# A change to a kernel

A Trainium2 kernel in raw Bass. Each change is traced through the code before it is run; then its result is given, and at the end why.

## The inputs

From the reference program:

~~~python
D_MODEL = 1024
BATCH = 1
SEQ = 256
DEPTH = 2
MLA_HEADS = 8
MLA_NOPE = 64
MLA_ROPE = 32
MLA_V = 64
Q_LORA = 384
KV_LORA = 256
ROPE_BASE = 10000.0
DSA_HEADS = 8
DSA_DIM = 64
IDX_HEADS = 8
IDX_DIM = 32
TOPK_MAX = 256
D_MIX = MLA_HEADS * MLA_V + DSA_HEADS * DSA_DIM
N_EXPERTS = 16
N_GROUPS = 4
EXPERTS_PER_GROUP = N_EXPERTS // N_GROUPS
TOP_K_EXPERTS = 2
GROUP_SCORE_K = 2
D_FF_EXPERT = 512
ALPHA = (2.0 * DEPTH) ** 0.25
BETA = (8.0 * DEPTH) ** -0.25
Q_BLOCK = 128
LN_EPS = 1e-5
RMS_EPS = 1e-6
SPLIT_SIZES = (Q_LORA, KV_LORA, MLA_ROPE, DSA_HEADS * DSA_DIM, DSA_DIM, DSA_DIM,
               IDX_HEADS * IDX_DIM, IDX_DIM, IDX_HEADS)
SPLIT_POINTS = tuple(int(v) for v in np.cumsum(SPLIT_SIZES)[:-1])
IN_COLS = int(sum(SPLIT_SIZES))
DSA_V_START = int(sum(SPLIT_SIZES[:5]))
N_A_LAYERS = DEPTH // 2
N_B_LAYERS = DEPTH - N_A_LAYERS
HG_HEADS = 8
HG_DIM = D_MODEL // HG_HEADS
HG_CHUNK = 32
SW_Q_HEADS = 16
SW_KV_HEADS = 4
SW_WINDOW = 128
REL_BUCKETS = 32
def setup_inputs(seed=0):
    out = dict(first_inputs(seed))
    for name, value in second_inputs(seed + 1).items():
        if name != "x":
            out[name + "_2"] = value
    return out
def setup_inputs(seed=0):
    import zlib
    import numpy as np
    out = dict(_drawn_inputs(seed))
    spreads = {}
    factors = {'q_norm_g': 8.0,
     'kv_norm_g': 8.0,
     'router_bias': 3.987,
     'hgrn_lb_logits_2': 4.801,
     'hgrn_gnorm_w_2': 30.892,
     'swa_sinks_2': 24.175,
     'rel_bias_2': 4.093,
     'ffn_conv_b_2': 8.0}
    for name, (base, spread) in spreads.items():
        noise = np.random.default_rng([zlib.crc32(name.encode()), seed]).standard_normal(out[name].shape)
        drawn = base * np.exp(spread * noise) if base else spread * noise
        out[name] = __import__('jax').numpy.asarray(drawn.astype(out[name].dtype))
    for name, factor in factors.items():
        out[name] = (out[name] * factor).astype(out[name].dtype)
    return out
~~~

## The kernel

This version passes the check below. Parts that the changes do not touch are left out, as marked.

~~~python
from contextlib import ExitStack
import numpy as np
import concourse.bass as bass
from concourse import mybir
from concourse.alu_op_type import AluOpType as ALU
F32 = mybir.dt.float32
F32R = mybir.dt.float32r
I32 = mybir.dt.int32
U32 = mybir.dt.uint32
ACT = mybir.ActivationFunctionType
AX = mybir.AxisListType
P = 128
T = 256
NT = T // P
D = 1024
KD = D // P
DEPTH = 2
ALPHA = (2.0 * DEPTH) ** 0.25
LN_EPS, RMS_EPS = 1e-5, 1e-6
NEG = -1.0e30
PICKED = -3.0e38
Q_LORA, KV_LORA, ROPE, HEADS, HD, IDX_HEADS, IDX_DIM = 384, 256, 32, 8, 64, 8, 32
NOPE = 64
QK = NOPE + ROPE
# ... lines 25 to 37 left out
KEYS = [P * (t + 1) for t in range(NT)]
K0 = [0, P]
NK = sum(KEYS)
SLOPES = [2.0 ** (-8.0 * (h + 1) / HEADS) for h in range(HEADS)]
E, GROUPS, EPG, FF = 16, 4, 4, 512
CAP = 64
# ... lines 44 to 47 left out
SWQ, SWKV, SWD = 16, 4, 64
# ... lines 49 to 52 left out
STEPS = FFN // 256
# ... lines 54 to 60 left out
        self.place, self.before, self.step, self.turns = place, before, 0, 1
class Ring:
    def __init__(self, size):
        self.size, self.count, self.at = size, [0] * size, 0
        self.open = None
    def take(self, place=None):
        if place is None:
            place = self.at % self.size
# ... lines 69 to 83 left out
def const_arrays():
# ... lines 85 to 89 left out
    ident = np.eye(P, dtype=np.float32)
    before = np.triu(np.ones((P, P), np.float32), 1)
    q = np.arange(P)
    causal = np.zeros((P, NK), np.float32)
    for i in range(NT):
        s = np.arange(KEYS[i])
# ... lines 96 to 102 stand in the diff
    rep[HD:, 1] = rep[:HD, 1]
    pos = np.tile(np.arange(CAP, dtype=np.float32), (P, 1))
    eidx = np.tile(np.arange(E, dtype=np.float32), (P, 1))
    gidx = np.tile(np.repeat(np.arange(GROUPS, dtype=np.float32), EPG), (P, 1))
    s, tt = np.arange(P)[:, None], np.arange(P)[None, :]
# ... lines 108 to 126 left out
def plan():
    ring, banks = Ring(NSLOT), Ring(8)
    W, J, freed, order = {}, {}, {}, []
# ... lines 130 to 133 left out
    def job(*name, bank=None):
        J[name] = banks.take(bank)
# ... lines 136 to 138 left out
        for n, by in (("f1", "ikdk"), ("f2", "ikdk"), ("c", "c"), ("iq", "iq"), ("a", "a"), ("b", "b"), ("d", "d"),
                      ("e", "e"), ("qup0", "q10"), ("qup1", "q11"), ("uk", "kn3"), ("uv", "v1")):
# ... lines 141 to 171 left out
    ring.size, ring.at = RAW_SLOTS, 0
# ... lines 173 to 214 left out
def plan_ffn(load, job, ring, banks, order, l):
# ... lines 216 to 230 left out
    for c in range(2):
        job(l, f"U2{c}", bank=c)
    for i in range(GC // 2):
        load((l, f"Fw{i}"), ("down_used", (l - 2) * (GC // 2 - 1) + i + 1, 0) if i < GC // 2 - 1 else (l, "z11"))
    for n, b in (("00", 4), ("01", 5), ("10", 6), ("11", 7)):
        job(l, "z" + n, bank=b)
# ... lines 237 to 249 stand in the diff
            job(l, y + n)
    for n in ("00", "01", "10", "11"):
        job(l, y + "xT" + n)
def build(nc, io, out):
    W, J, freed, order = plan()
    with ExitStack() as ctx:
        def sb(name, shape, dt=F32):
            return ctx.enter_context(nc.sbuf_tensor(name, shape, dt))
        sems = {}
        def sem(name):
            if name not in sems:
                sems[name] = ctx.enter_context(nc.semaphore(name))
            return sems[name]
# ... lines 263 to 265 left out
        bank = [ctx.enter_context(nc.psum_tensor(f"bank{b}", [P, 512], F32)) for b in range(8)]
# ... lines 267 to 277 left out
        ident = sb("ident", [P, P])
# ... lines 279 to 281 left out
        causal, negdist, before = tables[:, 0:NK], tables[:, NK:2 * NK], tables[:, 2 * NK:2 * NK + P]
# ... lines 283 to 288 left out
        ln_mv = sb("ln_mv", [P, NT, 2])
        ln_std = sb("ln_std", [P, NT])
# ... lines 291 to 296 stand in the diff
        eidx = sb("eidx", [P, E])
        gidx = sb("gidx", [P, E])
# ... lines 299 to 315 left out
        sinks = sb("sinks", [P, 2, SWQ])
        sinkexp = sb("sinkexp", [P, SWQ, NT])
        ARENA = 17450
        arena = sb("arena", [P, ARENA])
        def carve(spec):
            got, at = {}, 0
            for name, *shape in spec:
                n = int(np.prod(shape))
                v = arena[:, at:at + n]
                if len(shape) == 2:
                    v = v.rearrange("p (a b) -> p a b", a=shape[0])
                elif len(shape) == 3:
                    v = v.rearrange("p (a b c) -> p a b c", a=shape[0], b=shape[1])
                got[name] = v
                at += n
            assert at <= ARENA, (at, spec)
            return got
# ... lines 333 to 340 stand in the diff
        C = carve([("Qt", HG_HEADS, T), ("Kt", HG_HEADS, T), ("SX", HG_HEADS, P), ("SA", HG_HEADS, NT * P), ("Pd", HG_HEADS, T), ("Sd", HG_HEADS, T),
                   ("Q", HG_HEADS, T), ("K", HG_HEADS, T), ("V", NT, D)])
        C["mixT"] = C["Qt"]
        C["O"] = C["Q"].rearrange("p h t -> p (h t)").rearrange("p (t n) -> p t n", t=NT)
# ... lines 345 to 353 stand in the diff
            v = u.before + more
            return v if i is None or u.step == 0 else v + i * u.step
        def loaded(eng, name, i=None):
            u = W[name]
            v = 16 * (u.before + 1)
            eng.wait_ge(slot_full[u.place], v if i is None else v + i * (16 * u.step))
            return u
        def reuse(pe, name, i=None):
            u = J[name]
            if u.before > 0:
                pe.wait_ge(bank_free[u.place], at(u, i))
            return bank[u.place]
        def done(ins, name):
            ins.then_inc(bank_full[J[name].place], 1)
        def produced(eng, name, i=None):
            eng.wait_ge(bank_full[J[name].place], at(J[name], i, 1))
            return bank[J[name].place]
        def drained(ins, name):
            ins.then_inc(bank_free[J[name].place], 1)
        def evacuated(eng, name, i=None):
            eng.wait_ge(bank_free[J[name].place], at(J[name], i, 1))
        class Chain:
            def __init__(self, eng, name):
                self.eng, self.sem, self.n, self.base = eng, sem(name), 0, None
            def __call__(self, ins):
                self.n += 1
                ins.then_inc(self.sem, 1)
                self.eng.wait_ge(self.sem, self.n if self.base is None else self.base + self.n)
# ... lines 382 to 388 left out
            return w[:, :, :, :].rearrange("p a k n -> p (a k n)")
        def rows_name(n):
# ... lines 391 to 396 stand in the diff
            cols = {"f1": (C_DK, C_IQ), "f2": (C_IK, IN_COLS), "iq": (C_IQ, C_IK), "a": (0, 256), "b": (256, 512),
                    "c": (512, C_DQ), "d": (C_DQ, C_DQ + 256), "e": (C_DQ + 256, C_DK)}
            if l >= DEPTH:
# ... lines 400 to 494 left out
        def _(pool):
            pool.memset(ones[:, :], 1.0).then_inc(sem("pool_set"), 1)
# ... lines 497 to 502 stand in the diff
                pool.dma_start(ln_gb[:, 0, :], g.unsqueeze(0).to_broadcast([P, D])).then_inc(sem("ln_rows"), 16)
                pool.dma_start(ln_gb[:, 1, :], b.unsqueeze(0).to_broadcast([P, D])).then_inc(sem("ln_rows"), 16)
            pool.memset(gscore[:, :, :], NEG).then_inc(sem("pool_set2"), 1)
            pool.dma_start(router[:, :, :], io["router_w"].rearrange("(k p) n -> p k n", p=P)).then_inc(sem("router_in"), 16)
            pool.dma_start(rbias[:, :], io["router_bias"].unsqueeze(0).to_broadcast([P, E])).then_inc(sem("router_in"), 16)
# ... lines 508 to 516 stand in the diff
            pool.dma_start(sinks[:, 0, :], io["swa_sinks_2"].to_broadcast([P, SWQ])).then_inc(sem("sinks_in"), 16)
            pool.wait_ge(sem("ln_done"), 8)
# ... lines 519 to 534 left out
            pool.dma_start(F["band"], io["c_band"]).then_inc(sem("band_in"), 16)
            pool.dma_start(F["rel"][0:NBUCKET, :], io["rel_bias_2"]).then_inc(sem("rel_in"), 16)
            pool.dma_start(F["pick"][0:NBUCKET, :], io["c_pick"]).then_inc(sem("rel_in"), 16)
            def conv_rows(l):
                pool.dma_start(F["cw_rows"][0:88, 0, :], io["ffn_conv_w_2"][l].rearrange("k n -> (k n)").rearrange("(r p) -> r p", p=P)[0:88, :]).then_inc(sem("cw_in"), 16)
                pool.dma_start(F["cw_rows"][0:44, 1, :], io["ffn_conv_w_2"][l].rearrange("k n -> (k n)").rearrange("(r p) -> r p", p=P)[88:132, :]).then_inc(sem("cw_in"), 16)
                pool.dma_start(F["cw_rows"][44:88, 1, :], io["ffn_conv_b_2"][l].rearrange("(r p) -> r p", p=P)).then_inc(sem("cw_in"), 16)
# ... lines 542 to 544 left out
            pool.dma_start(skew, F["bias"].rearrange("p h n -> p (h n)")).then_inc(sem("skew_out"), 16)
            pool.wait_ge(sem("skew_out"), 16)
            for t, o in ((0, P), (1, 0)):
                src = bass.AP(skew.tensor, P - 1 + o, [[SWQ * NK - 1, P], [NK, SWQ], [1, KEYS[t]]])
                pool.dma_start(F["bias"][:, :, K0[t]:K0[t] + KEYS[t]], src).then_inc(sem("skew_in"), 16)
            pool.wait_ge(sem("skew_in"), 32)
            pool.wait_ge(sem("band_in"), 16)
# ... lines 552 to 557 stand in the diff
            link = Chain(act, "act_chain")
            act.dma_start(rep[:, :, :], io["c_rep"]).then_inc(sem("rep_in"), 16)
            for l in range(DEPTH):
# ... lines 561 to 563 left out
            act.dma_start(negdist, io["c_negdist"]).then_inc(sem("masks_in"), 16)
            act.dma_start(rope_cs[:, :, :], io["c_rope"].rearrange("t p n -> p t n")).then_inc(sem("masks_in"), 16)
            act.dma_start(before, io["c_before"]).then_inc(sem("masks_in"), 16)
            def copy(dst, src):
                return nc.scalar.activation(dst, src, ACT.Copy)
            def transposed(l, y):
                for t in range(NT):
                    for g in range(2):
                        b = produced(act, (l, f"{y}xT{t}{g}"))
                        drained(copy(xT[:, 4 * g:4 * g + 4, P * t:P * (t + 1)],
                                     b[:, :].rearrange("p (c n) -> p c n", c=4)), (l, f"{y}xT{t}{g}"))
            def split_slot(l, name, n):
                raw = slot(loaded(act, (l, name)), KD, 256)
                for ab in range(2):
                    copy(w_high[n % 2][:, ab, :, :], raw[:, :, P * ab:P * (ab + 1)]).then_inc(sem("high_ready"), 1)
            def transposed_split(l, y, whole=False):
                for t in range(NT):
                    for g in range(2):
                        b = produced(act, (l, f"{y}xT{t}{g}"))
                        if whole:
                            copy(xT[:, 4 * g:4 * g + 4, P * t:P * (t + 1)], b[:, :].rearrange("p (c n) -> p c n", c=4))
                        copy(x_high[:, 4 * g:4 * g + 4, P * t:P * (t + 1)], b[:, :].rearrange("p (c n) -> p c n", c=4)).then_inc(sem("x_high_ready"), 1)
            def norm_std(k):
# ... lines 587 to 617 stand in the diff
                copy(A["ikdk"][64:64 + ROPE, 0, :], b[64:64 + ROPE, 0:T])
                drained(copy(A["ikdk"][:, 1, :], b[:, T:2 * T]), (l, "ikdk"))
                b = produced(act, (l, "iq"))
                drained(copy(A["iqT"], b[:, :].rearrange("p (c n) -> p c n", c=2)), (l, "iq"))
# ... lines 622 to 627 left out
                drained(copy(A["ikdkT"], b[:, :].rearrange("p (c n) -> p c n", c=2)), (l, "rep"))
# ... lines 629 to 639 left out
                for h in range(IDX_HEADS):
# ... lines 641 to 643 left out
                    drained(nc.scalar.activation(A["relu"][:, h % 2, :], b[:, 0:NK], ACT.Relu, scale=IDX_DIM ** -0.5), (l, f"idx{h}"))
# ... lines 645 to 648 left out
                b = produced(act, (l, "ms"))
                nc.scalar.activation(A["rstd"][:, 0, :], b[:, 0:T], ACT.Sqrt, bias=eps[:, 1:2], scale=1.0 / Q_LORA)
# ... lines 651 to 657 stand in the diff
                        drained(copy(A["q_tok"][:, t, 384 * h:384 * (h + 1)], b[:, 0:384]), (l, f"q{t}{h}"))
                for j in range(4):
                    b = produced(act, (l, f"kn{j}"))
                    drained(copy(A["kT"][0:NOPE, 2 * j:2 * j + 2, :], b[0:NOPE, :].rearrange("p (c n) -> p c n", c=2)), (l, f"kn{j}"))
                for t in range(NT):
                    b = produced(act, (l, f"v{t}"))
                    drained(copy(A["v_tok"][:, t, :], b[:, :]), (l, f"v{t}"))
# ... lines 665 to 671 stand in the diff
                def tokens(i):
                    for g in range(2):
                        b = produced(act, (l, f"G{g}"), i)
                        drained(copy(B["xe"][:, 4 * g:4 * g + 4, :], b[:, :].rearrange("p (c n) -> p c n", c=4)), (l, f"G{g}"))
                def pair(i, last=False):
# ... lines 677 to 681 left out
                    drained(copy(B["actT"], b[:, :].rearrange("p (c n) -> p c n", c=MF)), (l, "A"))
                    for g in range(2):
                        b = produced(act, (l, f"Y{g}"), i)
                        drained(copy(B["y"][:, 512 * g:512 * (g + 1)], b[:, :]), (l, f"Y{g}"))
                tokens(0)
                for q in range(4):
                    b = produced(act, (l, f"sgT{q}"))
                    drained(copy(B["sgT"][:, 2 * q:2 * q + 2, :], b[:, :].rearrange("p (c n) -> p c n", c=2)), (l, f"sgT{q}"))
# ... lines 690 to 692 left out
            def overflow(l):
                n_rounds = more_rounds(act, l)
                with act.If(n_rounds > 0):
                    with act.Fori(0, n_rounds) as r:
                        with act.Fori(0, PAIRS) as p:
# ... lines 698 to 701 left out
                            copy(B["sgp"], bank[6][:, 0:T]).then_inc(over(l, "act"), 1)
                            act.wait_ge(over(l, "pe"), 5 * n + 2)
                            nc.scalar.activation(B["silu"], bank[2][:, :], ACT.Silu).then_inc(over(l, "act"), 1)
                            act.wait_ge(over(l, "pe"), 5 * n + 3)
                            copy(B["actT"], bank[4][:, :].rearrange("p (c n) -> p c n", c=MF)).then_inc(over(l, "act"), 1)
                            act.wait_ge(over(l, "pe"), 5 * n + 4)
# ... lines 708 to 714 stand in the diff
                norm_std(2 * l)
                transposed(l, "y")
# ... lines 717 to 723 left out
            def recurrent():
                names = [f"h{n}{i}" for n in "qf" for i in range(4)]
                def split_rows(n):
                    u = loaded(act, (2, rows_name(n)))
                    for ab in range(2):
                        half = slice(SLOT // 2 * ab, SLOT // 2 * (ab + 1))
                        copy(flat(w_high[n % 2])[:, half], slots[u.place][:, half]).then_inc(sem("high_ready"), 1)
# ... lines 731 to 772 left out
            def feed_forward(l):
# ... lines 774 to 779 left out
                def step(j, i, following):
                    base = (l - 2) * STEPS + (STEPS - 1 if i is None else j)
                    more = 0 if i is None else 2 * i
                    for c in range(2):
# ... lines 784 to 788 left out
                        for ab in range(2):
                            w = F["cws"][:, j % 2, :].rearrange("p (k a c) -> p k a c", k=4, a=2)
                            last = nc.scalar.activation(F["conv"][:, 2 * c + ab, :], b[:, T * ab:T * (ab + 1)], ACT.Identity,
                                                        bias=w[:, 3, ab, c:c + 1], scale=w[:, 2, ab, c:c + 1])
                        last.then_inc(sem("conv_begun"), 1)
                    for c in range(2):
                        act.wait_ge(sem("conv_done"), 2 * base + c + 1 + 2 * more)
                        nc.scalar.activation(F["gate"][:, c, :], F["conv"][:, 2 * c, :], ACT.Silu).then_inc(sem("gate_done"), 1)
# ... lines 797 to 805 left out
            recurrent()
            norm_std(4)
# ... lines 808 to 814 stand in the diff
            names = ["kv0"] + [f"sq{i}" for i in range(4)]
            for n in range(2):
# ... lines 817 to 819 left out
            drained(copy(G["kraw"], b[:, :].rearrange("p (c n) -> p c n", c=2)), (3, "kv0"))
            b = produced(act, (3, "vv"))
            drained(copy(G["v"], b[:, :].rearrange("p (c n) -> p c n", c=2)), (3, "vv"))
            for i in range(SWKV):
                b = produced(act, (3, f"kR{i}"))
                drained(copy(G["kR"][:, i, :], b[:, 0:T]), (3, f"kR{i}"))
            for i in range(4):
# ... lines 827 to 829 left out
                drained(copy(G["qT"][:, 2 * i:2 * i + 2, :], b[:, :].rearrange("p (c n) -> p c n", c=2)), (3, f"sq{i}"))
# ... lines 831 to 836 left out
        def _(dve):
# ... lines 838 to 841 left out
            def norm(k, l, y, from_psum):
                for t in range(NT):
                    for h in range(2):
                        cols = slice(512 * h, 512 * (h + 1))
                        if from_psum:
                            b = produced(dve, (l, f"{y}{t}{h}"))
                            ins = V.scalar_tensor_tensor(res[:, t, cols], x_tok[:, t, cols], ALPHA, b[:, :], ALU.mult, ALU.add)
                            drained(ins, (l, f"{y}{t}{h}"))
# ... lines 850 to 855 left out
                    link(V.scalar_tensor_tensor(res[:, t, :], res[:, t, :], ln_mv[:, t, 0:1], ln_gb[:, 0, :], ALU.subtract, ALU.mult))
                    dve.wait_ge(sem("ln_root"), 2 * k + t + 1)
# ... lines 858 to 889 stand in the diff
                    dve.wait_ge(sem("masks_in"), 64)
                evacuated(dve, (l, "dviw"))
# ... lines 892 to 896 left out
                        last = V.scalar_tensor_tensor(work[:, c], A["relu"][:, h % 2, c], iw[:, t, h:h + 1], prev, ALU.mult, ALU.add)
# ... lines 898 to 901 left out
                V.tensor_tensor(A["qaT"], A["qaT"], A["rstd"][:, 0:1, :].to_broadcast([P, 3, T]), ALU.mult).then_inc(sem("latents"), 1)
                V.tensor_tensor(A["kvaT"], A["kvaT"], A["rstd"][:, 1:2, :].to_broadcast([P, 2, T]), ALU.mult).then_inc(sem("latents"), 1)
# ... lines 904 to 932 left out
                        dve.wait_ge(sem("q_roped"), l + 1)
# ... lines 934 to 959 stand in the diff
                    dve.wait_ge(sem("pool_set2"), 1)
                evacuated(dve, (l, "logit"))
                link(V.tensor_tensor(biased[:, :, :], aff[:, :, :], rbias[:, :].unsqueeze(1).to_broadcast([P, NT, E]), ALU.add))
                v = biased[:, :, :].rearrange("p t (g k) -> p (t g) k", g=GROUPS)
                V.tensor_tensor(pairs2[:, :, 0:3], v[:, :, 0:3], v[:, :, 1:4], ALU.add)
# ... lines 965 to 1026 left out
            def overflow(l):
                n_rounds = more_rounds(dve, l)
                with dve.If(n_rounds > 0):
                    V.tensor_copy(most[:, 2:3], most[:, 0:1]).then_inc(over(l, "added"), 1)
                    with dve.Fori(0, n_rounds) as r:
                        V.tensor_scalar(rank[:, :, :], rank[:, :, :], float(CAP), None, ALU.subtract).then_inc(over(l, "ranked"), 1)
                        with dve.Fori(0, PAIRS) as p:
                            n = r * PAIRS + p
                            dve.wait_ge(over(l, "ranked"), r + 1)
                            two = bass.ds(2 * p, 2)
                            for t in range(NT):
                                last = V.tensor_tensor(B["S"][:, t, 0:P].rearrange("p (e s) -> p e s", e=2),
                                                       rank[:, t, two].unsqueeze(2).to_broadcast([P, 2, CAP]),
                                                       pos[:, :].unsqueeze(1).to_broadcast([P, 2, CAP]), ALU.is_equal)
# ... lines 1041 to 1056 left out
                    V.tensor_copy(most[:, 3:4], most[:, 0:1]).then_inc(over(l, "done"), 1)
# ... lines 1058 to 1148 left out
                    V.tensor_tensor(C["O"][:, t, :], C["O"][:, t, :], res[:, t, :], ALU.mult).then_inc(sem("recur_out"), 1)
                dve.wait_ge(sem("recur_out"), 2)
            def feed_forward(l):
# ... lines 1152 to 1161 left out
                def step(j, i, following):
                    base = (l - 2) * STEPS + (STEPS - 1 if i is None else j)
# ... lines 1164 to 1188 left out
                    for c in range(2):
# ... lines 1190 to 1197 left out
                        V.tensor_tensor(g, F["gate"][:, c, :], F["conv"][:, 2 * c + 1, :], ALU.mult).then_inc(sem("gated"), 1)
# ... lines 1199 to 1212 left out
            link(V.tensor_scalar(sinks[:, 1, :], sinks[:, 0, :], -1.0, None, ALU.mult))
            low_tokens(2, "z", 2)
# ... lines 1215 to 1225 stand in the diff
        @block.tensor
        def _(pe):
            mm = nc.tensor.matmul
# ... lines 1229 to 1232 left out
            def tok(t):
                return slice(P * t, P * (t + 1))
            def transpose_x(l, y, ready):
                for t in range(NT):
                    ready(t)
                    for g in range(2):
                        b = reuse(pe, (l, f"{y}xT{t}{g}"))
                        for c in range(4):
# ... lines 1241 to 1275 stand in the diff
                    for h in range(2):
                        b = reuse(pe, (l, f"{y}{t}{h}"))
                        done(product(b[:, :], lambda c: mixT[:, c, tok(t)],
                                     lambda c: slot(us[c // 2], 2, 1024)[:, c % 2, 512 * h:512 * (h + 1)], KD), (l, f"{y}{t}{h}"))
            def mixer(l):
# ... lines 1281 to 1300 left out
                for t in range(NT):
                    o = T + N_IKW * t
                    nc.tensor.transpose(b[:, o:o + N_IKW], A["ikdk"][0:N_IKW, 0, tok(t)], ident[0:N_IKW, 0:N_IKW])
                for t in range(NT):
                    o = O_KR + ROPE * t
                    last = nc.tensor.transpose(b[:, o:o + ROPE], A["ikdk"][64:64 + ROPE, 0, tok(t)], ident[64:64 + ROPE, 64:64 + ROPE])
# ... lines 1307 to 1313 stand in the diff
                pair("a")
                evacuated(pe, (l, "iq"))
                evacuated(pe, (l, "rep"))
                for h in range(IDX_HEADS):
                    b = reuse(pe, (l, f"idx{h}"))
# ... lines 1319 to 1363 left out
                def score(k, t, dst):
                    if k < HEADS:
                        return mm(dst, A["qT"][0:QK, k, tok(t)], A["kT"][0:QK, k, 0:KEYS[t]], start=True, stop=True)
                    h = k - HEADS
                    r = slice(64 * (h % 2), 64 * (h % 2) + 64)
                    return mm(dst, A["dqT"][r, h // 2, tok(t)], A["ikdkT"][r, 1, 0:KEYS[t]], start=True, stop=True)
                def value(k, t):
                    return A["v_tok"][:, t, HD * k:HD * (k + 1)] if k < HEADS else A["dv"][:, t, :]
# ... lines 1372 to 1407 left out
            def gate_up(l, banks_gu):
                for q, (m, half) in enumerate((m, half) for half in range(2) for m in "gu"):
                    ws = [slot(W[(l, f"{m}{e}{half}")], 4, 512) for e in range(2)]
                    for c in range(4):
                        for e in range(2):
                            rows = slice(CAP * e, CAP * (e + 1))
# ... lines 1414 to 1417 left out
            def down(l, out, half):
                for c in range(MF):
                    for e in range(2):
                        rows = slice(CAP * e, CAP * (e + 1))
# ... lines 1422 to 1424 left out
            def experts(l):
# ... lines 1426 to 1432 left out
                def pair(i, last_pair=False):
                    evacuated(pe, (l, "G0"), i)
                    evacuated(pe, (l, "G1"), i)
                    bs = [reuse(pe, (l, "Hg"), i), reuse(pe, (l, "Hu"), i)]
# ... lines 1437 to 1591 left out
                        last = nc.tensor.transpose(b[:, tok(c)], C["O"][:, i // 2, tok(4 * (i % 2) + c)], ident[:, :])
# ... lines 1593 to 1601 left out
            def feed_forward(l):
# ... lines 1603 to 1619 left out
                bs = [[reuse(pe, (l, f"z{t}{h}")) for h in range(2)] for t in range(NT)]
# ... lines 1621 to 1654 left out
            def score(k, t, dst):
                r = slice(64 * (k % 2), 64 * (k % 2) + 64)
                return mm(dst, G["qT"][r, k // 2, tok(t)], G["kR"][r, k // 4, 0:KEYS[t]], start=True, stop=True)
# ... lines 1658 to 1680 left out
~~~

## The check

Each version is built for the chip and then run in the instruction-level simulator with its race detector on. The run must end, and the outputs must be finite and agree with the reference within bounds. A version can fail by a data race, a semaphore race, a deadlock, NaN or inf, wrong values, a read of memory that it has not written, or a refusal by the build. The simulator fills memory that was never written with NaN and refuses most reads of bytes that still belong to an earlier tile. The race detector takes semaphore waits and drains, with what follows from them, as order. Queue order serves between TensorE's matmuls and transposes, except in the row-tile case below; on another engine it does not order a compute instruction's write after an earlier compute instruction's read, whatever the distance. It also counts as data races, when nothing orders them, two engines on one PSUM bank and 32-partition quadrant, reads included; two matmuls from different row tiles of one tiling mode into one bank and quadrant; and two Pool instructions in which different Q7 cores both read or both write the same 16 partitions, the cores being counted from each operand's start partition. A wait on an engine's compute instruction covers its earlier compute instructions. Most reads of SBUF or PSUM bytes last written under another tensor's name are refused, padding included.

## Change 1, to the kernel above

~~~diff
--- before.py
+++ after.py
@@ -96,7 +96,8 @@
         causal[:, K0[i]:K0[i] + KEYS[i]] = np.where(s[None, :] <= (q + i * P)[:, None], 0.0, NEG)
     negdist = np.zeros((P, NK), np.float32)
     for i in range(NT):
-        negdist[:, K0[i]:K0[i] + KEYS[i]] = np.arange(KEYS[i])[None, :] - (q + i * P)[:, None]
+        apart = np.arange(KEYS[i])[None, :] - (q + i * P)[:, None]
+        negdist[:, K0[i]:K0[i] + KEYS[i]] = np.where(apart <= 0, apart, NEG)
     rep = np.zeros((P, 2, P), np.float32)
     rep[:IDX_DIM, 0] = np.tile(np.eye(IDX_DIM), (1, P // IDX_DIM))
     rep[:HD, 1] = np.tile(np.eye(HD), (1, P // HD))
@@ -237,13 +238,15 @@
     if l < 3:
         plan_norm(job, l, "z", False)
 def plan_heads(job, l, heads):
-    for k in range(heads + 3):
-        if k < heads:
-            job(l, f"S{k}")
-        if 0 <= k - 2 < heads:
-            job(l, f"T{k - 2}")
-        if 0 <= k - 3 < heads and (k - 3) % 2 == 0:
-            job(l, f"O{(k - 3) // 2}")
+    for p in range(heads // 2 + 3):
+        if p < heads // 2:
+            job(l, f"S{2 * p}")
+            job(l, f"S{2 * p + 1}")
+        if p >= 3:
+            job(l, f"O{p - 3}")
+        if 0 <= p - 2 < heads // 2:
+            job(l, f"T{2 * p - 4}")
+            job(l, f"T{2 * p - 3}")
 def plan_norm(job, l, y, with_y):
     if with_y:
         for n in ("00", "01", "10", "11"):
@@ -291,6 +294,7 @@
         negmax = sb("negmax", [P, 2 * HEADS, NT])
         rowsum = sb("rowsum", [P, 2 * HEADS, NT])
         rinv = sb("rinv", [P, 2 * HEADS, NT])
+        qscale = sb("qscale", [P, HEADS // 2])
         router = sb("router", [P, KD, E])
         rbias = sb("rbias", [P, E])
         pos = sb("pos", [P, CAP])
@@ -333,8 +337,8 @@
         A = carve([("ikdk", 2, T), ("ikdkT", 2, T), ("iqT", 2, T), ("dqT", 4, T), ("qaT", 3, T), ("kvaT", 2, T),
                    ("sq", 5, T), ("rstd", 2, T), ("q_tok", NT, HEADS * QK), ("rt", NT * HEADS, 2 * 16), ("krt", NT, ROPE), ("kr_tok", NT, QK),
                    ("qT", HEADS, T), ("kT", HEADS, T), ("v_tok", NT, HEADS * HD), ("dv", NT, HD), ("iw", NT, IDX_HEADS),
-                   ("relu", 2, NK), ("work", NK), ("top8", NT, 8), ("msel", NK), ("bias", 2, NK),
-                   ("prob", 3, NK), ("probT", 2, NK)])
+                   ("relu", 2, NK), ("work", NK), ("top8", NT, 8), ("msel", NK), ("probT", 4, NK)])
+        A["prob"] = carve([("used", 20, T), ("prob", 6, NK)])["prob"]
         A["mixT"] = carve([("latents", 10, T), ("mixT", 8, T)])["mixT"]
         B = carve([("S", NT, E * CAP), ("SG", NT, E * CAP), ("sgT", PAIRS, T), ("sgp", T), ("xe", KD, 2 * CAP),
                    ("silu", FF), ("act", FF), ("actT", MF, 2 * CAP), ("y", D)])
@@ -345,9 +349,9 @@
         C["O2"] = C["K"].rearrange("p h t -> p (h t)").rearrange("p (t n) -> p t n", t=NT)
         F = carve([("gT", GC, T), ("conv", 4, T), ("gate", 2, T), ("cw_rows", 2, P), ("cw", 4, CH), ("cws", 2, 16), ("bias", SWQ, NK),
                    ("band", NK), ("rel", SWQ), ("pick", NK)])
-        G = carve([("qT", 8, T), ("kraw", 2, T), ("kR", SWKV, T), ("v", NT, T), ("probT", 2, NK), ("prob", 3, NK)])
+        G = carve([("qT", 8, T), ("kraw", 2, T), ("kR", SWKV, T), ("v", NT, T), ("prob", 6, NK)])
         G["bias"] = F["bias"]
-        G["mixT"] = carve([("used", 54, T), ("mixT", 8, T)])["mixT"]
+        G.update(carve([("used", 54, T), ("mixT", 8, T), ("probT", 4, NK)]))
         def slot(u, k, n):
             return slots[u.place][:, 0:k * n].rearrange("p (k n) -> p k n", k=k)
         def at(u, i, more=0):
@@ -391,6 +395,7 @@
             return f"h{'iv'[n // 4]}{n % 4 // 2}{n % 2}"
         block = ctx.enter_context(nc.Block())
         heads_before = {0: 0, 1: 2 * HEADS, 3: 4 * HEADS}
+        pairs_before = {0: 0, 1: HEADS, 3: 2 * HEADS}
         def w_src(name, p=None):
             l, n = name
             win = io["w_in"]
@@ -497,6 +502,8 @@
             pool.memset(eps[:, 0:1], LN_EPS).then_inc(sem("pool_set"), 1)
             pool.memset(eps[:, 1:2], RMS_EPS).then_inc(sem("pool_set"), 1)
             pool.memset(A["kr_tok"], 0.0).then_inc(sem("pool_set"), 1)
+            for h in range(HEADS):
+                pool.memset(qscale[HD * (h % 2):HD * (h % 2) + HD, h // 2:h // 2 + 1], HD ** -0.5 / SLOPES[h]).then_inc(sem("pool_set"), 1)
             def norm_rows(k, g, b):
                 if k:
                     pool.wait_ge(sem("ln_done"), 2 * k)
@@ -508,9 +515,20 @@
             pool.dma_start(pos[:, :], io["c_pos"]).then_inc(sem("router_in"), 16)
             pool.dma_start(eidx[:, :], io["c_eidx"]).then_inc(sem("router_in"), 16)
             pool.dma_start(gidx[:, :], io["c_gidx"]).then_inc(sem("router_in"), 16)
+            def normalise(l, heads, probs):
+                for p in range(heads // 2):
+                    pool.wait_ge(sem("rinv_ready"), pairs_before[l] + p + 1)
+                    k = 2 * p % 6
+                    for t in range(NT):
+                        w = probs[:, k:k + 2, K0[t]:K0[t] + KEYS[t]]
+                        by = rinv[:, 2 * p:2 * p + 2, t:t + 1].to_broadcast([P, 2, KEYS[t]])
+                        ins = nc.gpsimd.tensor_tensor(w, w, by, ALU.mult)
+                    ins.then_inc(sem("probs_ready"), 1)
             norm_rows(0, io["ln1_g"][0], io["ln1_b"][0])
+            normalise(0, 2 * HEADS, A["prob"])
             norm_rows(1, io["ln2_g"][0], io["ln2_b"][0])
             norm_rows(2, io["ln1_g"][1], io["ln1_b"][1])
+            normalise(1, 2 * HEADS, A["prob"])
             norm_rows(3, io["ln2_g"][1], io["ln2_b"][1])
             pool.dma_start(lb_rows[:, :], io["hgrn_lb_logits_2"].rearrange("a (c p) -> (a c) p", p=P)).then_inc(sem("lb_in"), 16)
             pool.dma_start(gnorm[:, :], io["hgrn_gnorm_w_2"].to_broadcast([P, P])).then_inc(sem("gnorm_in"), 16)
@@ -552,6 +570,7 @@
             nc.gpsimd.tensor_tensor(F["bias"], F["bias"], F["band"].unsqueeze(1).to_broadcast([P, SWQ, NK]), ALU.add).then_inc(sem("bias_ready"), 1)
             norm_rows(6, io["ln_mix_g_2"][1], io["ln_mix_b_2"][1])
             conv_rows(1)
+            normalise(3, SWQ, G["prob"])
             norm_rows(7, io["ln_ffn_g_2"][1], io["ln_ffn_b_2"][1])
         @block.scalar
         def _(act):
@@ -587,31 +606,27 @@
                 for t in range(NT):
                     act.wait_ge(sem("ln_moments"), 2 * k + t + 1)
                     nc.scalar.activation(ln_std[:, t:t + 1], ln_mv[:, t, 1:2], ACT.Sqrt, bias=eps[:, 0:1]).then_inc(sem("ln_root"), 1)
-            def softmax_heads(l, heads, probs, probsT, outT, sink=False, scaled_here=0):
+            def softmax_heads(l, heads, probs, probsT, outT, sink=False, copied_here=0):
                 base = heads_before[l]
-                for k in range(heads + 4):
-                    if k < heads:
+                for p in range(heads // 2 + 4):
+                    for k in (2 * p, 2 * p + 1) if p < heads // 2 else ():
                         act.wait_ge(sem("max_ready"), base + k + 1)
                         if sink:
                             nc.scalar.activation(sinkexp[:, k, :], negmax[:, k, :], ACT.Exp, bias=sinks[:, 0, k:k + 1])
                         for t in range(NT):
-                            w = probs[:, k % 3, K0[t]:K0[t] + KEYS[t]]
-                            last = nc.scalar.activation(w, w, ACT.Exp, bias=negmax[:, k, t:t + 1], accum_out=rowsum[:, k, t:t + 1])
-                        last.then_inc(sem("exp_done"), 1)
-                    if 1 <= k <= scaled_here:
-                        j = k - 1
-                        act.wait_ge(sem("rinv_ready"), l * scaled_here + j + 1)
-                        for t in range(NT):
-                            w = probs[:, j % 3, K0[t]:K0[t] + KEYS[t]]
-                            last = nc.scalar.activation(w, w, ACT.Copy, scale=rinv[:, j, t:t + 1])
-                        last.then_inc(sem("probs_scaled"), 1)
-                    if 0 <= k - 2 < heads:
-                        b = produced(act, (l, f"T{k - 2}"))
-                        drained(copy(probsT[:, k % 2, :], b[:, 0:NK]), (l, f"T{k - 2}"))
-                    if k >= 4 and k % 2 == 0:
-                        j = (k - 4) // 2
-                        b = produced(act, (l, f"O{j}"))
-                        drained(copy(outT[:, j, :], b[:, 0:T]), (l, f"O{j}"))
+                            w = probs[:, k % 6, K0[t]:K0[t] + KEYS[t]]
+                            last = nc.scalar.activation(w, w, ACT.Exp, bias=negmax[:, k, t:t + 1], scale=-1.0, accum_out=rowsum[:, k, t:t + 1])
+                        if k % 2:
+                            last.then_inc(sem("exp_done"), 1)
+                    if 0 <= p - 4:
+                        b = produced(act, (l, f"O{p - 4}"))
+                        drained(copy(outT[:, p - 4, :], b[:, 0:T]), (l, f"O{p - 4}"))
+                    for k in (2 * p - 4, 2 * p - 3):
+                        if 0 <= k < copied_here:
+                            b = produced(act, (l, f"T{k}"))
+                            if k >= 4:
+                                produced(act, (l, f"O{k // 2 - 2}"))
+                            drained(copy(probsT[:, k % 4, :], b[:, 0:NK]), (l, f"T{k}"))
             def mixer(l):
                 b = produced(act, (l, "ikdk"))
                 copy(A["ikdk"][0:N_IKW, 0, :], b[0:N_IKW, 0:T])
@@ -651,7 +666,9 @@
                 drained(nc.scalar.activation(A["rstd"][:, 1, :], b[:, T:2 * T], ACT.Sqrt, bias=eps[:, 1:2], scale=1.0 / KV_LORA), (l, "ms"))
                 for i, n in enumerate("de"):
                     b = produced(act, (l, n))
-                    drained(copy(A["dqT"][:, 2 * i:2 * i + 2, :], b[:, :].rearrange("p (c n) -> p c n", c=2)), (l, n))
+                    for c in range(2):
+                        last = nc.scalar.activation(A["dqT"][:, 2 * i + c, :], b[:, T * c:T * (c + 1)], ACT.Copy, scale=qscale[:, 2 * i + c:2 * i + c + 1])
+                    drained(last, (l, n))
                 for t in range(NT):
                     for h in range(2):
                         b = produced(act, (l, f"q{t}{h}"))
@@ -665,7 +682,7 @@
                 for j in range(4):
                     b = produced(act, (l, f"qT{j}"))
                     drained(copy(A["qT"][0:QK, 2 * j:2 * j + 2, :], b[0:QK, :].rearrange("p (c n) -> p c n", c=2)), (l, f"qT{j}"))
-                softmax_heads(l, 2 * HEADS, A["prob"], A["probT"], A["mixT"], scaled_here=HEADS)
+                softmax_heads(l, 2 * HEADS, A["prob"], A["probT"], A["mixT"], copied_here=HEADS)
             def experts(l):
                 b = produced(act, (l, "logit"))
                 drained(nc.scalar.activation(aff[:, :, :], b[:, 0:NT * E].rearrange("p (t e) -> p t e", t=NT), ACT.Sigmoid), (l, "logit"))
@@ -708,7 +725,7 @@
                             for g in range(2):
                                 last = copy(B["y"][:, 512 * g:512 * (g + 1)], bank[5 + g][:, :])
                             last.then_inc(over(l, "act"), 1)
-            act.wait_ge(sem("pool_set"), 4)
+            act.wait_ge(sem("pool_set"), 4 + HEADS)
             transposed(0, "in")
             for l in range(DEPTH):
                 mixer(l)
@@ -808,7 +825,7 @@
             transposed_split(2, "y")
             for i in range(SWQ):
                 b = produced(act, (2, f"rb{i}"))
-                drained(copy(F["bias"][:, i, :], b[:, 0:NK]), (2, f"rb{i}"))
+                drained(nc.scalar.activation(F["bias"][:, i, :], b[:, 0:NK], ACT.Copy, scale=SWD ** 0.5), (2, f"rb{i}"))
             feed_forward(2)
             norm_std(5)
             transposed_split(2, "z", whole=True)
@@ -858,32 +875,30 @@
                     link(V.reciprocal(ln_std[:, t:t + 1], ln_std[:, t:t + 1]))
                     V.scalar_tensor_tensor(x_tok[:, t, :], res[:, t, :], ln_std[:, t:t + 1], ln_gb[:, 1, :], ALU.mult, ALU.add)\
                         .then_inc(sem("ln_done"), 1)
-            def softmax_head(l, k, probs, scale, bias, sink=False):
-                base = heads_before[l]
+            def softmax_scores(l, k, probs, scale, bias, sink=False):
                 b = produced(dve, (l, f"S{k}"))
-                if k >= 3:
-                    produced(dve, (l, f"T{k - 3}"))
-                ins = V.scalar_tensor_tensor(probs[:, k % 3, :], b[:, 0:NK], scale, bias, ALU.mult, ALU.add)
-                drained(ins, (l, f"S{k}"))
-                evacuated(dve, (l, f"S{k}"))
-                for t in range(NT):
-                    last = V.tensor_reduce(negmax[:, k, t:t + 1], probs[:, k % 3, K0[t]:K0[t] + KEYS[t]], AX.X, ALU.max, negate=True)
+                if k >= 6:
+                    produced(dve, (l, f"T{k - 6}"))
+                for t in range(NT):
+                    c = slice(K0[t], K0[t] + KEYS[t])
+                    start = sinks[:, 1, k:k + 1] if sink else -PICKED
+                    last = V.tensor_tensor_reduce(out=probs[:, k % 6, c], in0=b[:, c], in1=bias[:, c], scale=-scale, scalar=start,
+                                                  op0=ALU.add, op1=ALU.min, accum_out=negmax[:, k, t:t + 1])
+                last.then_inc(sem("max_ready"), 1)
+                dve.wait_ge(sem("max_ready"), heads_before[l] + k + 1)
+                drained(V.engine_nop(), (l, f"S{k}"))
+            def reciprocals(l, p, sink=False):
+                dve.wait_ge(sem("exp_done"), pairs_before[l] + p + 1)
+                two = slice(2 * p, 2 * p + 2)
                 if sink:
-                    link(last)
-                    last = V.tensor_scalar(negmax[:, k, :], negmax[:, k, :], sinks[:, 1, k:k + 1], None, ALU.min)
-                last.then_inc(sem("max_ready"), 1)
-            def normalise(l, k, probs, sink=False):
-                dve.wait_ge(sem("exp_done"), heads_before[l] + k + 1)
-                if sink:
-                    link(V.tensor_tensor(rowsum[:, k, :], rowsum[:, k, :], sinkexp[:, k, :], ALU.add))
-                if l < DEPTH and k < HEADS:
-                    V.reciprocal(rinv[:, k, :], rowsum[:, k, :]).then_inc(sem("rinv_ready"), 1)
-                    return
-                link(V.reciprocal(rinv[:, k, :], rowsum[:, k, :]))
-                for t in range(NT):
-                    w = probs[:, k % 3, K0[t]:K0[t] + KEYS[t]]
-                    last = V.tensor_scalar(w, w, rinv[:, k, t:t + 1], None, ALU.mult)
-                last.then_inc(sem("probs_ready"), 1)
+                    link(V.tensor_tensor(rowsum[:, two, :], rowsum[:, two, :], sinkexp[:, two, :], ALU.add))
+                V.reciprocal(rinv[:, two, :], rowsum[:, two, :]).then_inc(sem("rinv_ready"), 1)
+            def copy_probs(l, p, probsT):
+                for k in (2 * p, 2 * p + 1):
+                    b = produced(dve, (l, f"T{k}"))
+                    if k >= 4:
+                        produced(dve, (l, f"O{k // 2 - 2}"))
+                    drained(V.tensor_copy(probsT[:, k % 4, :], b[:, 0:NK]), (l, f"T{k}"))
             def mixer(l):
                 work, causal_, iw = A["work"], causal, A["iw"]
                 if l == 0:
@@ -934,26 +949,30 @@
                 b = produced(dve, (l, "krT"))
                 drained(V.tensor_copy(A["kT"][NOPE:QK, :, :], b[NOPE:QK, 0:T].unsqueeze(1).to_broadcast([ROPE, HEADS, T])), (l, "krT"))
                 pr = A["prob"]
-                for k in range(2 * HEADS + 1):
-                    if k < HEADS:
-                        softmax_head(l, k, pr, QK ** -0.5, causal_)
-                    elif k < 2 * HEADS:
-                        j = k - HEADS
-                        link(V.scalar_tensor_tensor(A["bias"][:, k % 2, :], negdist, SLOPES[j], A["msel"], ALU.mult, ALU.add))
-                        softmax_head(l, k, pr, HD ** -0.5, A["bias"][:, k % 2, :])
-                    if k >= 1:
-                        normalise(l, k - 1, pr)
-                    if k < HEADS:
-                        for t in range(NT):
-                            last = V.max(A["top8"][:, t, :], work[:, K0[t]:K0[t] + KEYS[t]])
-                        link(last)
-                        for t in range(NT):
-                            c = slice(K0[t], K0[t] + KEYS[t])
-                            last = V.match_replace(work[:, c], A["top8"][:, t, :], work[:, c], PICKED)
-                        link(last)
-                    if k == HEADS - 1:
+                def pick_eight():
+                    for t in range(NT):
+                        last = V.max(A["top8"][:, t, :], work[:, K0[t]:K0[t] + KEYS[t]])
+                    link(last)
+                    for t in range(NT):
+                        c = slice(K0[t], K0[t] + KEYS[t])
+                        last = V.match_replace(work[:, c], A["top8"][:, t, :], work[:, c], PICKED)
+                    link(last)
+                for p in range(HEADS + 2):
+                    for k in (2 * p, 2 * p + 1) if p < HEADS else ():
+                        if k < HEADS:
+                            softmax_scores(l, k, pr, QK ** -0.5, causal_)
+                        else:
+                            softmax_scores(l, k, pr, SLOPES[k - HEADS], A["msel"])
+                    if 1 <= p <= HEADS:
+                        reciprocals(l, p - 1)
+                    if HEADS // 2 <= p - 2:
+                        copy_probs(l, p - 2, A["probT"])
+                    if p < HEADS // 2:
+                        pick_eight()
+                        pick_eight()
+                    if p == HEADS // 2 - 1:
                         link(V.tensor_scalar(work, work, PICKED / 2, 1.0, ALU.is_lt, ALU.subtract))
-                        link(V.scalar_tensor_tensor(A["msel"], work, -NEG, causal_, ALU.mult, ALU.add))
+                        link(V.scalar_tensor_tensor(A["msel"], work, -NEG, negdist, ALU.mult, ALU.add))
             def route(l):
                 if l == 0:
                     dve.wait_ge(sem("router_in"), 80)
@@ -1215,11 +1234,13 @@
             for n, name in enumerate(["kv0"] + [f"sq{i}" for i in range(4)]):
                 low_slot(3, name, KV_UNIT + n)
             dve.wait_ge(sem("bias_ready"), 1)
-            for k in range(SWQ + 1):
-                if k < SWQ:
-                    softmax_head(3, k, G["prob"], SWD ** -0.5, G["bias"][:, k, :], sink=True)
-                if k >= 1:
-                    normalise(3, k - 1, G["prob"], sink=True)
+            for p in range(SWQ // 2 + 2):
+                for k in (2 * p, 2 * p + 1) if p < SWQ // 2 else ():
+                    softmax_scores(3, k, G["prob"], SWD ** -0.5, G["bias"][:, k, :], sink=True)
+                if 1 <= p <= SWQ // 2:
+                    reciprocals(3, p - 1, sink=True)
+                if p >= 2:
+                    copy_probs(3, p - 2, G["probT"])
             norm(6, 3, "y", True)
             feed_forward(3)
             norm(7, 3, "z", True)
@@ -1241,35 +1262,33 @@
                             last = nc.tensor.transpose(b[:, P * c:P * (c + 1)], x_tok[:, t, P * (4 * g + c):P * (4 * g + c + 1)], ident[:, :])
                         done(last, (l, f"{y}xT{t}{g}"))
             def heads(l, n, score, value, probs, probsT):
-                for k in range(n + 3):
-                    if k < n:
-                        b = reuse(pe, (l, f"S{k}"))
+                for p in range(n // 2 + 3):
+                    if p < n // 2:
+                        bs = [reuse(pe, (l, f"S{2 * p + i}")) for i in range(2)]
                         for t in range(NT):
-                            last = score(k, t, b[:, K0[t]:K0[t] + KEYS[t]])
-                        done(last, (l, f"S{k}"))
-                    if 0 <= k - 2 < n:
-                        j = k - 2
-                        b = reuse(pe, (l, f"T{j}"))
-                        if l < DEPTH and j < HEADS:
-                            pe.wait_ge(sem("probs_scaled"), HEADS * l + j + 1)
-                        else:
-                            pe.wait_ge(sem("probs_ready"), HEADS * l + j - HEADS + 1 if l < DEPTH else HEADS * DEPTH + j + 1)
-                        for c in range(3):
-                            last = nc.tensor.transpose(b[:, tok(c)], probs[:, j % 3, tok(c)], ident[:, :])
-                        done(last, (l, f"T{j}"))
-                    if 0 <= k - 3 < n:
-                        j = k - 3
-                        o = f"O{j // 2}"
-                        if j % 2 == 0:
-                            reuse(pe, (l, o))
-                        b = bank[J[(l, o)].place]
-                        rows = slice(64 * (j % 2), 64 * (j % 2) + 64)
-                        evacuated(pe, (l, f"T{j}"))
-                        mm(b[rows, 0:P], value(j, 0), probsT[:, j % 2, 0:P], start=True, stop=True)
-                        mm(b[rows, P:T], value(j, 0), probsT[:, j % 2, P:2 * P], start=True, stop=False)
-                        last = mm(b[rows, P:T], value(j, 1), probsT[:, j % 2, 2 * P:3 * P], start=False, stop=True)
-                        if j % 2:
-                            done(last, (l, o))
+                            for i in range(2):
+                                last = score(2 * p + i, t, bs[i][:, K0[t]:K0[t] + KEYS[t]])
+                                if t == NT - 1:
+                                    done(last, (l, f"S{2 * p + i}"))
+                    if p >= 3:
+                        j = p - 3
+                        b = reuse(pe, (l, f"O{j}"))
+                        for i in range(2):
+                            evacuated(pe, (l, f"T{2 * j + i}"))
+                        for c, t in enumerate((0, 0, 1)):
+                            for i in range(2):
+                                k = 2 * j + i
+                                q = slice(0, P) if c == 0 else slice(P, T)
+                                last = mm(b[64 * i:64 * i + 64, q], value(k, t), probsT[:, k % 4, tok(c)], start=(c < 2), stop=(c != 1))
+                        done(last, (l, f"O{j}"))
+                    if 0 <= p - 2 < n // 2:
+                        j = p - 2
+                        pe.wait_ge(sem("probs_ready"), pairs_before[l] + j + 1)
+                        for k in (2 * j, 2 * j + 1):
+                            b = reuse(pe, (l, f"T{k}"))
+                            for c in range(3):
+                                last = nc.tensor.transpose(b[:, tok(c)], probs[:, k % 6, tok(c)], ident[:, :])
+                            done(last, (l, f"T{k}"))
             def project_out(l, y, mixT, names):
                 us = [loaded(pe, (l, n)) for n in names]
                 for t in range(NT):
@@ -1307,7 +1326,7 @@
                 done(last, (l, "dviw"))
                 if l == 0:
                     pe.wait_ge(sem("rep_in"), 16)
-                    pe.wait_ge(sem("pool_set"), 4)
+                    pe.wait_ge(sem("pool_set"), 4 + HEADS)
                 b = reuse(pe, (l, "rep"))
                 mm(b[:, 0:T], rep[0:IDX_DIM, 0, :], A["ikdk"][0:IDX_DIM, 0, :], start=True, stop=True)
                 done(mm(b[:, T:2 * T], rep[0:HD, 1, :], A["ikdk"][0:HD, 1, :], start=True, stop=True), (l, "rep"))
~~~

### Trace

1. Hunks in order.
- `negdist` now holds `NEG` above the diagonal.
- `plan_heads` orders jobs per pair: S, S, O, T, T.
- New tensor `qscale` [128, 4].
- Arena A: `bias` goes, `probT` gets 4 slots, `prob` gets 6 slots at word 20·256. Arena G: `prob` gets 6 slots, `probT` moves behind `mixT`.
- New `pairs_before` = {0:0, 1:8, 3:16}.
- Pool: eight `qscale` memsets on `pool_set`, and `normalise`, which waits on `rinv_ready` and raises `probs_ready`.
- ScalarE: `softmax_heads` runs per pair with `scale=-1.0`. The `dqT` copies take `qscale`, the `rb` copies take `SWD ** 0.5`, and `pool_set` is waited at 12.
- VectorE: `tensor_tensor_reduce` plus `engine_nop`, `reciprocals`, `copy_probs`, `pick_eight`, and `msel` built from `negdist`.
- TensorE: `heads` runs per pair, and `pool_set` is waited at 12.

2. Space, in fp32 words per partition. A adds up as 512+512+512+1024+768+512 = 3840, sq 1280 (5120), rstd 512, q_tok 1536, rt 512, krt 64, kr_tok 192 (7936), qT 2048, kT 2048, v_tok 1024, dv 128, iw 16 (13200), relu 768, work 384, top8 16, msel 384, probT 1536, which gives 16288 ≤ 17450. G's second carve is 13824+2048+1536 = 17408 words, or 69632 bytes against 69800. It fits by 168 bytes. `qscale` adds 16 bytes. The full SBUF total cannot be formed from the printed lines.

3. What does `A["prob"]` overlap? It covers words 5120..7424, which are rstd, q_tok and the first 256 words of rt. VectorE first writes it after `produced(S0)`. S0 follows the qT transposes on TensorE, so the q_tok reads are finished. The rstd and rt readers on VectorE come before `q_roped`, and the lines that tie the qT transposes to it are left out. All of these are views of the one tensor `arena`, so no other tensor name is involved. `kr_tok` (7744..7936) lies past 7424, so its zero padding survives into layer 1. `mixT` ends at 4608, below `prob`.

4. G layout. `prob` is 4096..6400. F's `bias` starts after `gT`, whose size is not printed. `("used", 54, T)` suggests that F's live data ends by 13824. With bias 6144, band 384, rel 16 and pick 384, bias then starts at or below 6896. With GC = 16, gT 4096 + conv 1024 + gate 512 + cw_rows 256 + cw 176 + cws 32 = 6096, which would overlap `prob`. With GC = 18 the start is 6608 and the total 13536, which rounds to 53. With GC = 19 the start is 6864 and the total 13792, which rounds to 54. The lines defining GC and CH are left out, so nothing is concluded here. The cw, cws and cw_rows regions may lie under `prob`, and this is not decidable either.

5. `pool_set` receives 1+3+8 = 12 increments, all from Pool, and both waits ask for the full 12. The memsets write partitions 0..63 and 64..127 at columns h//2, so the bytes are disjoint. Memsets h=0 and h=1 write different partition groups, each counted from its own start partition, as the check does. Both start at core 0: h=1 has core 0 on partitions 64..79, and h=3 again has core 0 there. Every write to one 16-partition group of `qscale` therefore comes from the same core. Earlier full-height Pool writes touch those partitions with core 4, but in other tensors. The check's wording does not say whether the rule needs common bytes. Read literally, `pool.memset(A["kr_tok"], 0.0)` (core 4 on 64..79) and the h=1 memset (core 0 on 64..79) both write the same 16 partitions with no wait between them.

6. Values. TensorE holds q·k·(HD^-0.5/slope), with partition half h%2 and column h//2, which matches `dqT[r, h // 2]`. The reduce gives (in0+in1)·(−slope) = −(score + slope·`negdist`), and the min is −max. `Exp(-1·w + negmax)` = exp(s − max), as wanted. A masked entry is about −1e30 or −2e30, times −slope, and stays finite. The start value is +3e38, or −sink, which reproduces the old min. For layer 3, (qk + 8·bias)/8 restores the bias. The `band` is added unscaled, which is harmless for a pure mask, but its values are not printed.

7. Pair semaphores. `exp_done`, `rinv_ready` and `probs_ready` each rise once per pair: 8, 8 and 8, which matches the bases 0, 8 and 16. `max_ready` rises once per head. In `normalise` the two multiplies touch disjoint columns over all 128 partitions.

8. Reuse of `prob` slot k%6. VectorE waits on `produced(T{k-6})`, which follows `probs_ready`, Pool, `rinv_ready` and Exp. Reuse of `probT` slot k%4 waits on `produced(O{k//2-2})`, whose matmuls read that slot. TensorE issues that O before T{k} in the same trip, so the wait can be met.

9. Deadlock? Banks rotate mod 8 within a layer. The job offsets are S0–S3 at 0–3; p=2: S4 4, S5 5, T0 6, T1 7; p=3: S6 8, S7 9, O0 10, T2 11, T3 12; p=4: S8 13, S9 14, O1 15, T4 16, T5 17; p=5: S10 18, S11 19, O2 20. S10 reuses O0's bank, which ScalarE drains at its p=4 after Exp of heads 8 and 9, and those are already produced. S11 reuses T2's bank, drained at ScalarE p=3. In general S{2p} needs O{p-5}, S{2p+1} needs T{2p-8}, O{p-3} needs T{2p-7}, and T{2p-4}, T{2p-3} need S{2p-2}, S{2p-1}. VectorE copies T{2p-8} in trip p−2. `copy_probs(p-2)` needs Pool pair p−2, which needs `reciprocals` from trip p−1. No cycle forms, and the last trips (T15, O7) close the same way. Pool's `norm_rows(1)` comes after `normalise(0)`, and `norm_rows(2)` waits on `ln_done` 4 before `normalise(1)`, which is consistent.

10. Score matmuls. Heads 2p and 2p+1 use row tiles 0 and 64 but write different banks. The later T transposes and O matmuls in those banks go through `reuse`. A `produced` wait counts a bank's fills in order, and they are all TensorE increments.

11. O matmuls. Rows 0..63 and 64..127 are different quadrants. The Trainium skill, "PSUM — Partial Sum Buffer", states that groups in different quadrants of one bank are independent. c=1 clears bits but not data, and c=2 accumulates on columns 128..256.

12. The `engine_nop` comes after a wait on `max_ready`, so the bank is freed only after the reduce has read it. For `msel`, the `link` comes before S8's reduce, and eight `pick_eight` rounds remain. `rinv` is rewritten in the next layer after the `ln_done` chain. `sinkexp` is covered by `exp_done`.

13. Weighing. Counts, slots, banks and values close on the printed lines. The riskiest new data access is VectorE's overwrite of `prob`, closed by `produced(dve, (l, f"T{k - 6}"))`. Two points remain open: the G overlap with unprinted sizes, and the half-height Pool memsets. The latter become a race only if the core rule ignores bytes. No common byte is touched, so a pass is the likelier outcome, with a data race next.

Verdict before the run: it passes the check (chance of passing: 57 in 100).

### Result

The version failed with a data race.

~~~text
RaceCondition: Serialization hazard (Pool instruction with Q7 core 4 writing SBUF partitions 64-79 then Pool instruction with Q7 core 0 writing SBUF partitions 64-79): the earlier instruction is Pool instruction #8 and engine Pool is only synchronized with Pool instructions through #4 when the current instruction issues; two Q7 cores both reading, or both writing, the same 16 SBUF partitions at the same time can corrupt data and hang the Pool engine (seen on trn2 hardware). Make the Pool engine wait for the earlier instruction's completion before it issues the current one.
Earlier instruction:
I-653 :  PL Memset out=[dt.float32@arena_set+7744:[[17450, 128], [1, 192]]] mode=Const constant=0  update:S[pool_set]++1
Current instruction:
I-655 :  PL Memset out=[dt.float32@qscale_set+256:[[4, 64], [1, 1]]] mode=Const constant=1056964608  update:S[pool_set]++1
~~~

## Trying a fix

Trace step 5 found it: I-653 clears `kr_tok` with core 4 on partitions 64-79, I-655 writes `qscale` there with core 0. Pool must wait out the `kr_tok` memset before the loop, and the loop before the full-height `gscore` memset, which repeats the slip.

~~~diff
--- before.py
+++ after.py
@@ -503,6 +503,8 @@
             pool.memset(eps[:, 1:2], RMS_EPS).then_inc(sem("pool_set"), 1)
             pool.memset(A["kr_tok"], 0.0).then_inc(sem("pool_set"), 1)
+            pool.wait_ge(sem("pool_set"), 4)
             for h in range(HEADS):
                 pool.memset(qscale[HD * (h % 2):HD * (h % 2) + HD, h // 2:h // 2 + 1], HD ** -0.5 / SLOPES[h]).then_inc(sem("pool_set"), 1)
+            pool.wait_ge(sem("pool_set"), 4 + HEADS)
             def norm_rows(k, g, b):
                 if k:
~~~

Four memsets precede the loop and eight run in it, so waits for 4 and 12 can be met and order both changes of core mapping. Within the loop each partition group keeps one core. Neither wait adds an increment, so the waits of ScalarE and TensorE still fit. The remaining risk is a fault hidden behind this early stop, in the arena overlaps that rest on left-out sizes or in the new score values; a pass is likelier. Chance of passing: 77 in 100.

The patched version passed the check.

The pass bears out the cause: the first wait orders the reported pair, and the second orders the loop before the `gscore` memset. The patched version was not run on a chip. Neither wait was tested alone. The second rests partly on a left-out line: `gscore`'s declaration is not printed, so "full-height" is likely rather than shown. The patch keeps the change and orders a little more than the rule needs: the h=0 memset, which starts at partition 0, and later Pool DMAs also wait.

## Why change 1 failed

The rule comes from the check. Two Pool instructions race when different Q7 cores both read or both write the same 16 partitions and nothing, neither a wait nor a drain, orders them, cores counted from each operand's start partition; common bytes are not needed. Before the change, the printed set-up memsets all started at partition 0, so the cores matched. The message says that such a pair can corrupt data and hang the Pool engine, as seen on trn2. The Trainium skill, "GPSIMD Engine Reference", agrees that consecutive Pool instructions do not order the cores.

The trace in hindsight. Step 5 named the exact pair, but softened it with "The check's wording does not say whether the rule needs common bytes". Step 13 then leaned on "No common byte is touched" and called a pass likelier. The byte condition was assumed: the check defines this race by cores and groups of 16 partitions, not by bytes. The slice `qscale[HD * (h % 2):...]` in a Pool block with no wait there decided the case.

The sums of steps 2, 3 and 7 hold. Step 3's claim that the zero padding of `kr_tok` survives into layer 1 is likely false. The four `sgT` copies of two pairs each imply `PAIRS` = 8, though its line is left out; `B["silu"]` then covers words 7424..7936, so layer 0's experts write over that padding. `kT` takes only rows `NOPE:QK` of the transpose, so the values there need not be zero. Step 4's trial sizes do not fit `conv_rows`, which loads 44 rows of P biases for each layer. That makes GC = 22 likely, so `gT` takes 5632 words and `bias` starts at 7632, past the end of `prob` at 6400. On these sizes step 4's bound, a start "at or below 6896", is false: `bias` ends at 13776, and the 13824 words of `("used", 54, T)` cover it but not `rel`, `pick` and most of `band`. The patched version keeps those carves, and the check found no fault there.

Step 8's "in the same trip" is off by one: `heads` issues `O{k//2-2}` one trip before `T{k}`, so the wait can still be met. Step 10 gives row tiles 0 and 64 to every pair, but `score` reads rows `0:QK` for both heads of a pair when `k < HEADS`; the banks still differ.

To carry over. When a change adds or moves a Pool compute instruction, count the Q7 core of each 16-partition group from each operand's start partition and compare it with the Pool instructions before and after it that no wait or drain separates from it. Different cores both reading or both writing the same 16 partitions are a race for this check when nothing orders them, even in different tensors.
